# A change to a kernel

A Trainium2 kernel in raw Bass. Each change is traced through the code before it is run; then its result is given, and at the end why.

## The inputs

From the reference program:

~~~python
D_MODEL = 1024
BATCH = 1
SEQ = 1024
DEPTH = 1
D_CONV_A = D_MODEL
D_CONV_B = D_MODEL
K_SHORT = 3
K_CONF = 31
D_IN = 3 * D_CONV_A + 2 * D_CONV_B + 2 * D_MODEL
N_GROUPS = 4
EXPERTS_PER_GROUP = 8
N_EXPERTS = N_GROUPS * EXPERTS_PER_GROUP
TOP_K = 2
D_EXPERT = D_MODEL // 2
BLOCK_ROWS = 128
RMS_EPS = 1e-6
LN_EPS = 1e-5
kernel_name = "hybrid_shortconv_conformer_hmoe_block"
_drawn_inputs = setup_inputs
def setup_inputs(seed: int = 0) -> dict:
    key = jax.random.key(seed)
    ks = jax.random.split(key, 24)
    D, L = D_MODEL, DEPTH
    def nrm(k, shape, scale):
        return jax.random.normal(k, shape, jnp.float32) * scale
    return {
        "x": nrm(ks[0], (BATCH, SEQ, D), 1.0),
        "c": nrm(ks[1], (BATCH, D), 1.0),
        "w_ada": nrm(ks[2], (L, D, 6 * D), 0.5 * D ** -0.5),
        "b_ada": nrm(ks[3], (L, 6 * D), 0.02),
        "g_norm1": 1.0 + nrm(ks[4], (L, D), 0.05),
        "w_in": nrm(ks[5], (L, D, D_IN), D ** -0.5),
        "conv_a": nrm(ks[6], (L, K_SHORT, D_CONV_A), K_SHORT ** -0.5),
        "w_a_out": nrm(ks[7], (L, D_CONV_A, D), D_CONV_A ** -0.5),
        "conv_b": nrm(ks[8], (L, K_CONF, D_CONV_B), K_CONF ** -0.5),
        "b_conv_b": nrm(ks[9], (L, D_CONV_B), 0.02),
        "ln_conv_g": 1.0 + nrm(ks[10], (L, D_CONV_B), 0.05),
        "ln_conv_b": nrm(ks[11], (L, D_CONV_B), 0.02),
        "w_b_out": nrm(ks[12], (L, D_CONV_B, D), D_CONV_B ** -0.5),
        "w_o": nrm(ks[13], (L, D, D), D ** -0.5),
        "g_norm2": 1.0 + nrm(ks[14], (L, D), 0.05),
        "w_router_g": nrm(ks[15], (L, D, N_GROUPS), D ** -0.5),
        "b_router_g": nrm(ks[16], (L, N_GROUPS), 0.01),
        "w_router_e": nrm(ks[17], (L, D, N_EXPERTS), D ** -0.5),
        "b_router_e": nrm(ks[18], (L, N_EXPERTS), 0.01),
        "w_gate": nrm(ks[19], (L, N_EXPERTS, D, D_EXPERT), D ** -0.5),
        "w_up": nrm(ks[20], (L, N_EXPERTS, D, D_EXPERT), D ** -0.5),
        "w_down": nrm(ks[21], (L, N_EXPERTS, D_EXPERT, D), D_EXPERT ** -0.5),
        "g_final": 1.0 + nrm(ks[22], (D,), 0.05),
    }
def setup_inputs(seed=0):
    import zlib
    import numpy as np
    out = dict(_drawn_inputs(seed))
    spreads = {}
    factors = {'b_conv_b': 8.0,
     'ln_conv_g': 6.513,
     'ln_conv_b': 8.0,
     'g_norm2': 3.245,
     'b_router_g': 8.0,
     'b_router_e': 6.962}
    for name, (base, spread) in spreads.items():
        noise = np.random.default_rng([zlib.crc32(name.encode()), seed]).standard_normal(out[name].shape)
        drawn = base * np.exp(spread * noise) if base else spread * noise
        out[name] = __import__('jax').numpy.asarray(drawn.astype(out[name].dtype))
    for name, factor in factors.items():
        out[name] = (out[name] * factor).astype(out[name].dtype)
    return out
~~~

## The kernel

This version passes the check below. Parts that the changes do not touch are left out, as marked.

~~~python
from contextlib import ExitStack
import numpy as np
import concourse.bass as bass
from concourse import mybir
F32 = mybir.dt.float32
F32R = mybir.dt.float32r
I32 = mybir.dt.int32
ALU = mybir.AluOpType
ACT = mybir.ActivationFunctionType
AX_X = mybir.AxisListType.X
P = 128
RMS_EPS = 1e-6
LN_EPS = 1e-5
NEG = -3.0e38
KINDS = ["conf_gate", "conf_value", "short_c", "short_x", "short_b", "gate_a", "gate_b"]
W_IN_GROUP = {"short_b": 0, "short_c": 1, "short_x": 2, "conf_value": 3, "conf_gate": 4, "gate_a": 5, "gate_b": 6}
NK = len(KINDS)
W_SLOT = [0, 1, 2, 0, 1, 2, 1]
# ... lines 19 to 21 left out
PS_SLOT = [0, 1, 2, 3, 0, 1, 2]
ROW_CONV_A, ROW_BIAS_B, ROW_LN_G, ROW_LN_B, ROW_G1, ROW_SH, ROW_SC, ROW_C = 31, 34, 35, 36, 37, 38, 39, 40
N_ROWS = 41
CREDIT_SLAB = NK
CREDIT_ACT_EVAC = 4
CREDIT_DVE_EVAC = 3
# ... lines 28 to 31 left out
def slab_turn(n):
    j = n - 8 * NK
    slot = j % 3
    before = [8 * NK - 4, 8 * NK - 1, 8 * NK - 2][j] if j < 3 else n - 3
    return slot, 8 * W_PER_ROUND[slot] + j // 3, before
def encoder_block(nc, x, c, w_ada, b_ada, g_norm1, w_in, conv_a, w_a_out, conv_b, b_conv_b, ln_g, ln_b,
                  w_b_out, w_o, g_norm2, w_rg, b_rg, w_re, b_re, w_gate, w_up, w_down, g_final, out):
    S, D = x.shape
    KT = D // P
    NT = S // P
    H = S // 2
    KB, KA = conv_b.shape[0], conv_a.shape[0]
    PAD_B, PAD_A = KB // 2, KA // 2
# ... lines 45 to 47 left out
    F = w_gate.shape[2]
    FT = F // P
    PAIRS = 2 * S
    NBLK = PAIRS // P + NE
    NR = NG + NE
    assert D == S == 1024 and KT == 8 and NT == 8 and F == 512 and NBLK % 2 == 0
    with ExitStack() as ctx:
        base = (nc.sbuf_base + 63) // 64 * 64
        def at(name, offset, shape, dtype):
            return nc.alloc_sbuf_tensor_at(name, shape, dtype, offset=base + offset)
        T4 = 4 * D
        oA, oAl, oB, oBl = 0, 8 * T4, 16 * T4, 24 * T4
        oW = 32 * T4
        oS = oW + 9 * T4
        oR = oS + 4 * T4
        oM = oR + 4 * T4
        A_hi = at("A_hi", oA, [P, KT, S], F32R)
        A_lo = at("A_lo", oAl, [P, KT, S], F32R)
        B_hi = at("B_hi", oB, [P, KT, S], F32R)
        B_lo = at("B_lo", oBl, [P, KT, S], F32R)
        xn = at("xn", oB, [P, NT, D], F32)
        xnT = at("xnT", oAl, [P, KT, S], F32)
        conf = at("conf", oB, [P, KT * S], F32)
        conf_sq = at("conf_sq", oBl, [P, KT, S], F32)
        prow = at("prow", oBl, [P, D], F32)
        macc1 = at("macc1", oBl + T4, [P, 2, D], F32)
# ... lines 74 to 79 stand in the diff
        conv_acc_b = at("conv_acc_b", oBl + 4 * T4 + 32, [P, S], F32)
        gate_st = at("gate_st", oBl + 5 * T4 + 32, [P, 2, S], F32)
        w_raw = at("w_raw", oW, [P, 3, KT * P], F32)
        w_hi = at("w_hi", oW + 3 * T4, [P, 3, KT * P], F32R)
        w_lo = at("w_lo", oW + 6 * T4, [P, 3, KT * P], F32R)
        stream = at("stream", oS, [P, 4, D], F32)
        rows = at("rows", oR, [P, 4, D], F32)
# ... lines 87 to 95 left out
        s1 = at("s1", oM, [P, S], F32)
        s2 = small("s2", [P, S])
        ident = small("ident", [P, P])
        ones = small("ones", [P, P])
        mean_w = small("mean_w", [P, P])
        cols = small("cols", [P, KT, N_ROWS])
# ... lines 102 to 110 left out
        h2 = at("h2", oW + T4, [P, 2, D], F32)
        w_r = at("w_r", oW + 3 * T4, [P, KT, NR], F32)
        b_r = at("b_r", oW + 3 * T4 + 2048, [P, NR], F32)
        logits = at("logits", oW + 3 * T4 + 4096, [P, NT, NR], F32)
        tri = at("tri", oW + 3 * T4 + 8192, [P, P], F32)
        onesr = ones
        ro = [oW + 3 * T4 + 8192 + 512]
# ... lines 118 to 181 left out
        ps = ctx.enter_context(nc.psum_tensor("ps", [P, 4, S], F32))
# ... lines 183 to 189 left out
        def sem(name):
            return ctx.enter_context(nc.semaphore(name))
# ... lines 192 to 194 left out
        st_free = [sem(f"stream_free{i}") for i in range(4)]
        wr_full = [sem(f"w_raw_full{i}") for i in range(3)]
        w_hi_done, w_lo_done, pe_slab = sem("w_hi_done"), sem("w_lo_done"), sem("pe_slab")
        act_evac, dve_evac = sem("act_evac"), sem("dve_evac")
# ... lines 199 to 201 left out
        s_ssq, s_rstd, s_xn, s_xT, s_xTev = sem("ssq"), sem("rstd_x"), sem("xn_ready"), sem("xT_ps"), sem("xnT_ready")
        s_macc, s_modc, s_h, s_hhi, s_hlo = sem("macc1_ready"), sem("modc_ps"), sem("h_f32"), sem("h_hi"), sem("h_lo")
        sp_a, sp_g = sem("short_spilled"), [sem("gate_a_spilled"), sem("gate_b_spilled")]
        s_ahi, s_alo = sem("short_hi"), sem("short_lo")
        s_conf, s_mean, s_cent, s_sq, s_var = sem("conf_ready"), sem("mean_ps"), sem("centred"), sem("squared"), sem("var_ps")
        s_ln, s_lsig, s_sw, s_bhi, s_blo = sem("ln_t"), sem("ln_sig"), sem("swish"), sem("conf_hi"), sem("conf_lo")
# ... lines 208 to 225 left out
        ht_ps, ht_hi, ht_lo = sem("hT_ps"), sem("hT_hi_done"), sem("hT_lo_done")
        y_ev, y_st, h2_free, p_step, p_copy, moe_done = sem("y_evac"), sem("y_stored"), sem("h2_free"), sem("pool_step"), sem("pool_copy"), sem("moe_done")
        f_ssq, f_out, f_st = sem("f_ssq"), sem("f_out"), [sem(f"f_stored{i}") for i in range(4)]
        a_free, g_free, y_free = sem("short_free"), [sem("gate_a_free"), sem("gate_b_free")], sem("y_free")
        dve_held = sem("dve_held")
        x_full = [sem(f"x_full{i}") for i in range(NT)]
        s_a1, s_hp = sem("modulation_columns"), sem("h_f32_odd")
# ... lines 233 to 240 stand in the diff
        M_GA = M_A + KT
        M_GB = M_GA + KT
        M_G2 = M_GB + 2 * KT
        M_WO = M_G2 + 1
        M_XR = M_WO + KT
        def tile(m):
            return stream[:, m % 4, :]
        def load_tile(sp, m, src):
            if m >= 4:
                sp.wait_ge(st_free[m % 4], m // 4)
            sp.dma_start(tile(m), src).then_inc(st_full[m % 4], 16)
        def wait_tile(eng, m):
            eng.wait_ge(st_full[m % 4], 16 * (m // 4 + 1))
        def slab_in(kind, ch):
            col = W_IN_GROUP[kind] * D
            return w_in[:, bass.ds(ch * P + col, P)].rearrange("(k p) n -> p k n", p=P)
        def slab_out(n):
            j = n - NK * KT
# ... lines 259 to 262 left out
        def _(sp):
            def held(s, value):
                sp.wait_ge(s, value)
                sp.sem_inc(sp_step, 1)
            for src, r, n in ((conv_b, 0, KB), (conv_a, ROW_CONV_A, KA), (b_conv_b, ROW_BIAS_B, 1), (ln_g, ROW_LN_G, 1),
                              (ln_b, ROW_LN_B, 1), (g_norm1, ROW_G1, 1), (b_ada[0:2], ROW_SH, 2), (c, ROW_C, 1)):
                sp.dma_start(prow[r:r + n, :], src).then_inc(s_par, 16)
# ... lines 270 to 276 left out
            with sp.Fori(0, KT) as ch:
                for kind in range(NK):
                    s = W_SLOT[kind]
                    held(w_lo_done, ch * NK + (kind - W_BACK[kind] + 1 + CREDIT_SLAB))
                    sp.dma_start(raw3[:, s], slab_in(KINDS[kind], ch)).then_inc(wr_full[s], 16)
                    if kind in (0, 2, 4, 5):
                        q = (0, 2, 4, 5).index(kind)
                        held(st_free[q], ch + M_ADA2 // 4)
                        sp.dma_start(stream[:, q, :], w_ada[bass.ds(ch * P, P), (2 + q) * D:(3 + q) * D]).then_inc(st_full[q], 16)
            def load_slab(n):
                slot, _, before = slab_turn(n)
                sp.wait_ge(w_lo_done, before + 1 + CREDIT_SLAB)
                sp.dma_start(raw3[:, slot], slab_out(n)).then_inc(wr_full[slot], 16)
            n0 = NK * KT
# ... lines 291 to 309 left out
            for i in range(NT):
                load_tile(sp, M_XR + i, x[i * P:(i + 1) * P, :])
                if i == 0:
                    sp.wait_ge(pe_slab, n0 + 2 * KT + CREDIT_SLAB)
# ... lines 314 to 317 left out
            def load_gu(q, e):
                for part, w in ((0, w_gate), (1, w_up)):
                    dst = e_raw[:, q, part * D:(part + 1) * D].rearrange("p (k n) -> p k n", k=2)
                    src = w[bass.ds(e, 1), 2 * q * P:2 * (q + 1) * P, :].rearrange("a (p k) n -> p (a k) n", p=P)
                    sp.dma_start(dst, src).then_inc(e_full[q], 16)
            def load_down(q, e):
                src = w_down[bass.ds(e, 1), 2 * q * P:2 * (q + 1) * P, :].rearrange("a (k p) n -> p (a k) n", p=P)
                sp.dma_start(e_raw[:, 4 + q, :].rearrange("p (k n) -> p k n", k=2), src).then_inc(e_full[4 + q], 16)
# ... lines 326 to 338 left out
            with sp.Fori(0, NBLK) as b:
                with sp.If(b + 1 < n_blk):
# ... lines 341 to 345 left out
                    with sp.If(n_blk < b + 3):
                        for q in range(4):
                            sp.wait_ge(gu_lo, b * 4 + (4 + q + 1))
                            sp.sem_inc(e_full[q], 32)
                    e_down = expert_of(b + 1)
                    for q in range(2):
                        held(d_lo, b * 2 + (q + 1))
# ... lines 353 to 364 left out
        def _(pool):
            g = nc.gpsimd
            steps = [0]
            def step(ins):
                steps[0] += 1
                ins.then_inc(s_fill, 1)
                pool.wait_ge(s_fill, steps[0])
            def held(s, value):
                pool.wait_ge(s, value)
                pool.sem_inc(p_step, 1)
            g.memset(ones[:], 1.0)
            g.memset(mean_w[:], 1.0 / D)
            step(g.memset(ident[:], 0.0))
            step(g.affine_select(out=ident[:], in_=ident[:], compare_op=ALU.not_equal, fill=1.0, base=0,
                                 pattern=[[-1, P]], channel_multiplier=1))
            g.memset(rows[:], 0.0).then_inc(s_const, 1)
            pool.wait_ge(s_const, 1)
            pool.wait_ge(s_a1, 1)
            for k in range(1, KT, 2):
                if k >= 3:
# ... lines 385 to 391 stand in the diff
                    held(act_evac, ch * 4 + (3 + q + CREDIT_ACT_EVAC))
                    pool.dma_start(d_g[q][bass.ds(ch * P, P), :], gate_st[:, q, :]).then_inc(sp_g[q], 16)
# ... lines 394 to 399 stand in the diff
                pool.wait_ge(sp_ma, 16 * (j + 1))
                pool.sem_inc(st_free[(M_GA + j) % 4], 1)
            pool.wait_ge(pe_slab, NK * KT + 2 * KT + CREDIT_SLAB)
            pool.wait_ge(w_lo_done, NK * KT + 2 * KT + CREDIT_SLAB)
            step(g.affine_select(out=tri[:], in_=ones[:], compare_op=ALU.is_gt, fill=0.0, base=0,
                                 pattern=[[1, P]], channel_multiplier=-1))
# ... lines 406 to 414 left out
            pool.sem_inc(s_const, 1)
            for i in range(NT):
# ... lines 417 to 421 left out
                pool.sem_inc(st_free[(M_XR + i) % 4], 1)
                pool.wait_ge(sp_h2, 16 * (i + 1))
                pool.sem_inc(h2_free, 1)
# ... lines 425 to 427 left out
            def gather(slot, blk, n_copied):
                g.tensor_copy(g_idx[:, slot:slot + 1], idx_all[:, bass.ds(blk, 1)]).then_inc(p_copy, 1)
                held(p_copy, n_copied)
                g.indirect_dma_start(xg[:, slot, :], None, d_h2, bass.IndirectOffsetOnAxis(ap=g_idx[:, slot:slot + 1], axis=0),
                                     bounds_check=S - 1, oob_is_err=False).then_inc(xg_full[slot], 16)
            def scatter(rows_ap, idx_ap):
                g.indirect_dma_start(d_x1, bass.IndirectOffsetOnAxis(ap=idx_ap, axis=0), rows_ap, None,
                                     bounds_check=S - 1, oob_is_err=False, compute_op=ALU.add).then_inc(y_st, 16)
# ... lines 436 to 446 left out
            with pool.Fori(0, NBLK // 2 - 1) as pair:
                for s in range(2):
                    b = pair * 2 + (2 + s)
                    with pool.If(b < n_blk):
                        held(t_done, b + 1)
                        gather(s, b + 2, b * 2 + 2)
                        g.tensor_copy(s_idx[:, 1 - s:2 - s], idx_all[:, bass.ds(b - 1, 1)]).then_inc(p_copy, 1)
                        held(p_copy, b * 2 + 3)
                        pool.wait_ge(y_st, b * 16 - 16)
                        pool.sem_inc(y_free, 1)
                        held(y_ev, b + CREDIT_Y)
                        scatter(y_sb[:, 1 - s, :], s_idx[:, 1 - s:2 - s])
            g.tensor_copy(s_last[:], idx_all[:, bass.ds(n_blk - 1, 1)]).then_inc(p_copy, 1)
            held(p_copy, n_blk * 2 + 2)
            n_before = pool.value_load(tab[0:1, NBLK + 1:NBLK + 2], min_val=PAIRS // P - 1, max_val=NBLK - 2)
            pool.wait_ge(y_st, n_before * 16)
            held(y_ev, n_blk + CREDIT_Y)
            scatter(y_last[:], s_last[:])
            pool.wait_ge(y_st, n_blk * 16)
            pool.sem_inc(moe_done, 1)
        @block.scalar
        def _(act):
# ... lines 469 to 473 left out
            a.activation(sig_c[:], cols[:, :, ROW_C], ACT.Sigmoid).then_inc(s_sigc, 1)
            for i in range(NT):
# ... lines 476 to 479 left out
                a.activation(xn[:, i, :], xn[:, i, :], ACT.Copy, scale=rstd[:, i:i + 1]).then_inc(s_xn, 1)
            act.sem_inc(act_evac, CREDIT_ACT_EVAC)
            for q in range(2):
                act.sem_inc(g_free[q], CREDIT_FREE)
            def split(n, slot, full, before):
                act.wait_ge(wr_full[slot], full)
                act.wait_ge(pe_slab, before)
                a.copy(w_hi[:, slot, :], w_raw[:, slot, :]).then_inc(w_hi_done, 1)
            act.wait_ge(s_cols, 2)
            for kind in range(2):
                split(kind, W_SLOT[kind], 16, CREDIT_SLAB)
# ... lines 491 to 497 stand in the diff
                    n_done = ch * NK + (kind + 1 + CREDIT_SLAB)
                    if name == "conf_gate":
                        act.wait_ge(dve_evac, ch * 3 + (1 - 3 + CREDIT_DVE_EVAC))
                        act.wait_ge(pe_slab, n_done)
                        a.activation(sig_v[:], src, ACT.Sigmoid).then_inc(act_evac, 1)
                    if name == "short_c":
# ... lines 504 to 509 stand in the diff
                        act.wait_ge(pe_slab, n_done)
                        a.activation(gate_st[:, q, :], src, ACT.Sigmoid).then_inc(act_evac, 1)
                    k2, over = (kind + 2) % NK, (kind + 2) // NK
# ... lines 513 to 536 stand in the diff
                    for spilled in (sp_a, sp_g[0], sp_g[1]):
                        act.wait_ge(spilled, 16 * KT)
# ... lines 539 to 550 stand in the diff
                split2(n0 + KT + j + 2)
                if j == 1:
                    for q, slot in ((GT1, 2), (SH2, 3)):
                        act.wait_ge(s_bc, q + 1)
                        a.copy(rows[:, q, :], ps[:, slot, :]).then_inc(s_bcev, 1)
                if j == 3:
                    act.wait_ge(s_bc, 4)
                    a.copy(rows[:, GT2, :], ps[:, 3, :]).then_inc(s_bcev, 1)
            for k in range(KT):
                wait_tile(act, M_WO + k)
                act.wait_ge(pe_slab, n0 + 2 * KT + CREDIT_SLAB)
                a.copy(B_hi[:, k, :], tile(M_WO + k)).then_inc(s_ohi, 1)
            def h2_copy(i):
# ... lines 564 to 566 left out
                a.copy(s2[:], ps[:, 2, :]).then_inc(s_h2Tc, 1)
# ... lines 568 to 578 left out
            a.activation(act_warm[:], ident[:, 0:1], ACT.Sigmoid).then_inc(s_warm, 1)
            def gu_split(q, full, before):
                act.wait_ge(e_full[q], full)
                if before is not None:
                    act.wait_ge(gu_used, before)
                a.copy(e_hi[:, q, :], e_raw[:, q, :]).then_inc(gu_hi, 1)
            def d_split(q, full, before):
                act.wait_ge(e_full[4 + q], full)
                if before is not None:
                    act.wait_ge(d_used, before)
                a.copy(e_hi[:, 4 + q, :], e_raw[:, 4 + q, :]).then_inc(d_hi, 1)
            def x_hi(slot, value):
                act.wait_ge(t_done, value)
                a.copy(xT_hi[:, slot, :], ps[:, 2, :]).then_inc(xThi, 1)
            def h_hi(value):
                act.wait_ge(ht_ps, value)
                a.copy(hT_hi[:].rearrange("p f n -> p (f n)"), ps[:, 3, 0:F]).then_inc(ht_hi, 1)
            def gate(par, value, before):
# ... lines 597 to 599 left out
                a.activation(sg[:], ps[:, par, 0:F], ACT.Sigmoid).then_inc(sgd, 1)
# ... lines 601 to 631 left out
        def _(dve):
            v = nc.vector
            steps = [0]
            def step(ins):
                steps[0] += 1
                ins.then_inc(dv, 1)
                dve.wait_ge(dv, steps[0])
            def held(s, value):
                dve.wait_ge(s, value)
                dve.sem_inc(dve_held, 1)
            dve.wait_ge(s_parT, 1)
            v.tensor_copy(cols[:], ps[:, 2, 0:KT * N_ROWS]).then_inc(s_cols, 1)
# ... lines 644 to 646 left out
            dve.sem_inc(dve_evac, CREDIT_DVE_EVAC)
            dve.sem_inc(w_lo_done, CREDIT_SLAB)
            dve.sem_inc(a_free, CREDIT_FREE)
            dve.sem_inc(s_cols, 1)
            def split(slot, n_hi):
                dve.wait_ge(w_hi_done, n_hi)
                v.tensor_tensor(w_lo[:, slot, :], w_raw[:, slot, :], w_hi[:, slot, :].bitcast(F32), ALU.subtract).then_inc(w_lo_done, 1)
            def rms(stage, i):
                n = stage * NT + i + 1
                m, r, t = msq[:, i:i + 1], rstd[:, i:i + 1], newt[:, i:i + 1]
                v.tensor_scalar(m, ss[:, i:i + 1], 1.0 / D, RMS_EPS, ALU.mult, ALU.add).then_inc(s_msq, 1)
# ... lines 658 to 663 left out
            def xT_evac(i):
                dve.wait_ge(s_xT, i + 1)
                v.tensor_copy(xnT[:, :, i * P:(i + 1) * P], ps[:, i % 2, :].rearrange("p (k n) -> p k n", k=KT)).then_inc(s_xTev, 1)
            for i in range(NT):
# ... lines 668 to 671 left out
                for q in range(2):
                    m = M_ADA1 + 2 * i + q
                    wait_tile(dve, m)
                    if i == 0:
                        ins = v.tensor_scalar(macc1[:, q, :], tile(m), cols[:, i, ROW_C:ROW_C + 1], None, ALU.mult)
                    else:
                        ins = v.scalar_tensor_tensor(macc1[:, q, :], tile(m), cols[:, i, ROW_C:ROW_C + 1], macc1[:, q, :],
                                                     ALU.mult, ALU.add)
                    step(ins)
                    dve.sem_inc(st_free[m % 4], 1)
            dve.sem_inc(s_macc, 1)
            xT_evac(NT - 1)
            for kind in range(2):
                split(W_SLOT[kind], kind + 1)
            dve.wait_ge(s_modc, 1)
            step(v.tensor_tensor(modc[:], ps[:, 3, 0:2 * KT].rearrange("p (q k) -> p q k", q=2),
                                 cols[:, :, ROW_SH:ROW_SC + 1].rearrange("p k q -> p q k"), ALU.add))
            step(v.scalar_tensor_tensor(a1[:], modc[:, 1, :], 1.0, cols[:, :, ROW_G1], ALU.add, ALU.mult))
            dve.sem_inc(s_a1, 1)
# ... lines 691 to 695 left out
            def h_even(k):
                if k >= 2:
                    dve.wait_ge(s_hlo, k - 1)
                v.tensor_scalar(hsc[:, 0, :], xnT[:, k, :], a1[:, k:k + 1], modc[:, 0, k:k + 1], ALU.mult, ALU.add).then_inc(s_h, 1)
            h_even(0)
            for k in range(KT):
                if k % 2 == 0:
                    dve.wait_ge(s_h, k // 2 + 1)
                else:
                    dve.wait_ge(s_hp, k // 2 + 1)
                dve.wait_ge(s_hhi, k + 1)
                v.tensor_tensor(A_lo[:, k, :], hsc[:, k % 2, :], A_hi[:, k, :].bitcast(F32), ALU.subtract).then_inc(s_hlo, 1)
                if k % 2 == 0 and k + 2 < KT:
# ... lines 709 to 716 stand in the diff
                    ins.then_inc(dvl, 1)
                    dve.wait_ge(dvl, ch * N_STEPS + count[0])
                for kind in range(NK):
                    name = KINDS[kind]
                    src = ps[:, PS_SLOT[kind], :]
                    n_done = ch * NK + (kind + 1 + CREDIT_SLAB)
                    if kind == 0:
                        lstep(v.tensor_copy(colc[:], cols[:, bass.ds(ch, 1), :].rearrange("p a n -> p (a n)")))
                    if name == "conf_value":
                        dve.wait_ge(act_evac, ch * 4 + (1 + CREDIT_ACT_EVAC))
                        dve.wait_ge(pe_slab, n_done)
                        v.tensor_tensor(glu[:, PAD_B:PAD_B + S], src, sig_v[:], ALU.mult).then_inc(dve_evac, 1)
                        dve.wait_ge(dve_evac, ch * 3 + (1 + CREDIT_DVE_EVAC))
                    if name == "short_x":
                        dve.wait_ge(act_evac, ch * 4 + (2 + CREDIT_ACT_EVAC))
                        dve.wait_ge(pe_slab, n_done)
                        v.tensor_tensor(cx[:, PAD_A:PAD_A + S], src, c_sb[:], ALU.mult).then_inc(dve_evac, 1)
                        dve.wait_ge(dve_evac, ch * 3 + (2 + CREDIT_DVE_EVAC))
                        dve.wait_ge(a_free, ch + CREDIT_FREE)
                        for t in range(KA):
                            w = colc[:, ROW_CONV_A + t:ROW_CONV_A + t + 1]
                            if t == 0:
                                lstep(v.tensor_scalar(conv_acc_a[:], cx[:, t:t + S], w, None, ALU.mult))
                            else:
                                lstep(v.scalar_tensor_tensor(conv_acc_a[:], cx[:, t:t + S], w, conv_acc_a[:], ALU.mult, ALU.add))
                    if name == "short_b":
                        dve.wait_ge(pe_slab, n_done)
                        v.tensor_tensor(conv_acc_a[:], src, conv_acc_a[:], ALU.mult).then_inc(dve_evac, 1)
                    k2 = (kind + 2) % NK
                    split(W_SLOT[k2], ch * NK + (kind + 3))
                    if kind in (0, 2, 4, 6):
                        q = kind // 2
                        dve.wait_ge(st_full[q], ch * 16 + 16 * (M_ADA2 // 4 + 1))
# ... lines 750 to 772 stand in the diff
            def ln_t(k):
# ... lines 774 to 789 stand in the diff
                v.tensor_tensor(tile(M_GA + j), ps[:, j % 2, :], tile(M_GA + j), ALU.mult).then_inc(s_ma, 1)
                split2(n0 + j + 2)
                if j == 1:
                    dve.wait_ge(s_mean, 1)
# ... lines 794 to 800 stand in the diff
                    dve.wait_ge(s_lnv, 1)
# ... lines 802 to 813 stand in the diff
                wait_tile(dve, mg)
                step(v.tensor_tensor(s1[:], ps[:, j % 2, :], tile(mg), ALU.mult))
                dve.sem_inc(ev2, 1)
                dve.sem_inc(st_free[mg % 4], 1)
                wait_tile(dve, mm)
                if j >= 1:
                    dve.wait_ge(s_mlo, j)
                else:
                    dve.wait_ge(s_blo, KT)
                v.tensor_tensor(s2[:], s1[:], tile(mm), ALU.add).then_inc(s_m, 1)
                dve.wait_ge(s_m, j + 1)
                dve.sem_inc(st_free[mm % 4], 1)
                dve.wait_ge(s_mhi, j + 1)
                v.tensor_tensor(A_lo[:, j, :], s2[:], A_hi[:, j, :].bitcast(F32), ALU.subtract).then_inc(s_mlo, 1)
                split2(n0 + KT + j + 2)
                if j == 3:
                    dve.wait_ge(s_bc, A2 + 1)
                    step(v.tensor_copy(rows[:, A2, :], ps[:, 2, :]))
                    dve.sem_inc(s_bcdv, 1)
            wait_tile(dve, M_G2)
            step(v.scalar_tensor_tensor(rows[:, A2, :], rows[:, A2, :], 1.0, tile(M_G2), ALU.add, ALU.mult))
            dve.sem_inc(st_free[M_G2 % 4], 1)
            for k in range(KT):
                dve.wait_ge(s_ohi, k + 1)
                v.tensor_tensor(B_lo[:, k, :], tile(M_WO + k), B_hi[:, k, :].bitcast(F32), ALU.subtract).then_inc(s_olo, 1)
                dve.wait_ge(s_olo, k + 1)
                dve.sem_inc(st_free[(M_WO + k) % 4], 1)
            dve.wait_ge(s_bcev, 3)
            def logits_evac(i):
                dve.wait_ge(s_lg, i + 1)
                dve.wait_ge(s_wr_in, 64)
                v.tensor_tensor(logits[:, i, :], ps[:, 3, 0:NR], b_r[:], ALU.add).then_inc(s_lgev, 1)
            for i in range(NT):
                xt = tile(M_XR + i)
                dve.wait_ge(pe_o, i + 1)
                step(v.tensor_tensor(s1[:], ps[:, i % 2, :], rows[:, GT1, :], ALU.mult))
                dve.sem_inc(ev2, 1)
                wait_tile(dve, M_XR + i)
                v.tensor_tensor(xt, s1[:], xt, ALU.add).then_inc(s_x1, 1)
# ... lines 853 to 861 left out
                v.tensor_tensor(hh, hh, rows[:, SH2, :], ALU.add).then_inc(s_h2, 1)
# ... lines 863 to 880 left out
            dve.sem_inc(s_e, 1)
# ... lines 882 to 954 left out
            def x_lo(slot, value):
                dve.wait_ge(xThi, value)
                v.tensor_tensor(xT_lo[:, slot, :], ps[:, 2, :], xT_hi[:, slot, :].bitcast(F32), ALU.subtract).then_inc(xTlo, 1)
# ... lines 958 to 962 left out
            def h_lo(value):
                dve.wait_ge(ht_hi, value)
                v.tensor_tensor(hT_lo[:].rearrange("p f n -> p (f n)"), ps[:, 3, 0:F],
                                hT_hi[:].rearrange("p f n -> p (f n)").bitcast(F32), ALU.subtract).then_inc(ht_lo, 1)
            def y_out(dst, blk, used):
                dve.wait_ge(d_used, used)
                v.scalar_tensor_tensor(dst, ps[:, 3, :], w_all[:, bass.ds(blk, 1)], rows[:, GT2, :], ALU.mult, ALU.mult).then_inc(y_ev, 1)
# ... lines 970 to 1008 left out
        def _(pe):
            t = nc.tensor
            def three(dst, st_hi, st_lo, mv_hi, mv_lo, first, last):
                t.matmul(dst, st_hi, mv_hi, start=first, stop=False)
                t.matmul(dst, st_hi, mv_lo, start=False, stop=False)
                return t.matmul(dst, st_lo, mv_hi, start=False, stop=last)
            pe.sem_inc(pe_slab, CREDIT_SLAB)
            pe.wait_ge(s_fill, 2)
            pe.wait_ge(s_par, 16 * 8)
            for k in range(KT):
                last = t.transpose(ps[:, 2, k * N_ROWS:(k + 1) * N_ROWS], prow[0:N_ROWS, k * P:(k + 1) * P], ident[0:N_ROWS, 0:N_ROWS])
            last.then_inc(s_parT, 1)
            for i in range(NT):
                pe.wait_ge(s_xn, i + 1)
                if i >= 2:
                    pe.wait_ge(s_xTev, i - 1)
                for k in range(KT):
                    last = t.transpose(ps[:, i % 2, k * P:(k + 1) * P], xn[:, i, k * P:(k + 1) * P], ident[:])
                last.then_inc(s_xT, 1)
            pe.wait_ge(s_macc, 1)
            pe.wait_ge(s_const, 1)
            for q in range(2):
# ... lines 1031 to 1037 stand in the diff
                    for h in range(2):
# ... lines 1039 to 1074 stand in the diff
                last.then_inc(s_bc, 1)
            for j in range(KT):
                slot, _, _ = slab_turn(n0 + KT + j)
                pe.wait_ge(w_lo_done, n0 + KT + j + 1 + CREDIT_SLAB)
                if j < 2:
                    pe.wait_ge(s_ma, KT - 1 + j)
                else:
                    pe.wait_ge(ev2, j - 1)
                for k in range(KT):
                    if j == 0:
                        pe.wait_ge(s_blo, k + 1)
                    for h in range(2):
                        ch_ = slice(h * H, (h + 1) * H)
                        last = three(ps[:, j % 2, ch_], w_hi[:, slot, k * P:(k + 1) * P], w_lo[:, slot, k * P:(k + 1) * P],
                                     B_hi[:, k, ch_], B_lo[:, k, ch_], k == 0, k == KT - 1)
                last.then_inc(pe_slab, 1)
# ... lines 1091 to 1097 left out
            def h2_transpose(i):
# ... lines 1099 to 1103 left out
                for k in range(KT):
                    last = t.transpose(ps[:, 2, k * P:(k + 1) * P], h2[:, i % 2, k * P:(k + 1) * P], ident[:])
                last.then_inc(s_h2T, 1)
            def router(i):
# ... lines 1108 to 1113 left out
                for k in range(KT):
                    last = t.matmul(ps[:, 3, 0:NR], s2[:, k * P:(k + 1) * P], w_r[:, k, :], start=(k == 0), stop=(k == KT - 1))
                last.then_inc(s_lg, 1)
            pe.wait_ge(s_mlo, KT)
            for i in range(NT):
                pe.wait_ge(ev2, KT - 1 + i)
                for k in range(KT):
                    if i == 0:
                        pe.wait_ge(s_olo, k + 1)
                    for h in range(2):
                        ch_ = slice(h * H, (h + 1) * H)
                        last = three(ps[:, i % 2, ch_], A_hi[:, k, i * P:(i + 1) * P], A_lo[:, k, i * P:(i + 1) * P],
                                     B_hi[:, k, ch_], B_lo[:, k, ch_], k == 0, k == KT - 1)
                last.then_inc(pe_o, 1)
# ... lines 1128 to 1141 left out
            t.matmul(ps[0:NE, 3, H:H + 1], tri_i[0:NE, 0:NE], nb_e[:], start=True, stop=True).then_inc(s_pend, 1)
            def inverse(k):
                pe.wait_ge(s_ohr, k + 1)
                for i in range(NT):
                    last = t.matmul(ps[:, 2, 0:2 * NBLK], oh_r[:, k, i, :], inv_b[:, k, i].rearrange("p c b -> p (c b)"),
# ... lines 1147 to 1153 left out
            def rows_transpose(slot):
                for k in range(KT):
                    pair_k = xg[:, slot, k // 2 * 2 * P:(k // 2 + 1) * 2 * P].rearrange("t (p w) -> t w p", w=2)
                    cols_k = pair_k[:, k % 2, :]
                    last = t.transpose(ps[:, 2, k * P:(k + 1) * P], cols_k, ident[:])
                last.then_inc(t_done, 1)
            def hidden_transpose():
                for f in range(FT):
                    last = t.transpose(ps[:, 3, f * P:(f + 1) * P], hid[:, f * P:(f + 1) * P], ident[:])
                last.then_inc(ht_ps, 1)
            def gate_up(q, par, b):
                pe.wait_ge(gu_lo, b * 4 + (q + 1))
                for kk in range(2):
                    k = 2 * q + kk
                    for part in range(2):
                        mv = slice(part * D + kk * F, part * D + (kk + 1) * F)
                        last = three(ps[:, par, part * F:(part + 1) * F], xT_hi[:, par, k * P:(k + 1) * P], xT_lo[:, par, k * P:(k + 1) * P],
                                     e_hi[:, q, mv], e_lo[:, q, mv], k == 0, k == KT - 1)
                last.then_inc(gu_used, 1)
            def down(q, value):
                pe.wait_ge(d_lo, value)
                for kk in range(2):
                    f = 2 * q + kk
                    for h in range(2):
                        ch_ = slice(kk * D + h * H, kk * D + (h + 1) * H)
                        last = three(ps[:, 3, h * H:(h + 1) * H], hT_hi[:, f, :], hT_lo[:, f, :],
# ... lines 1180 to 1215 left out
def kernel(**inputs):
# ... lines 1217 to 1230 left out
    S, D = arrays["in_x_dram"].shape
# ... lines 1232 to 1235 left out
~~~

## The check

Each version is built for the chip and then run in the instruction-level simulator with its race detector on. The run must end, and the outputs must be finite and agree with the reference within bounds. A version can fail by a data race, a semaphore race, a deadlock, NaN or inf, wrong values, a read of memory that it has not written, or a refusal by the build. The simulator fills memory that was never written with NaN and refuses most reads of bytes that still belong to an earlier tile.

## Change 1, to the kernel above

~~~diff
--- before.py
+++ after.py
@@ -74,6 +74,9 @@
         hsc = at("hsc", oBl + 6 * T4, [P, 2, S], F32)
         junk0 = at("junk0", oBl + 5 * T4, [P, D], F32)
         sig_v = at("sig_v", oBl, [P, S], F32)
+        conf_sum = at("conf_sum", oBl, [P, S], F32)
+        ln_sig1 = at("ln_sig1", oBl + 7 * T4, [P, S], F32)
+        ln_sw0 = at("ln_sw0", oBl + 6 * T4, [P, S], F32)
         c_sb = at("c_sb", oBl + T4, [P, S], F32)
         cx = at("cx", oBl + 2 * T4, [P, S + 2 * PAD_A], F32)
         conv_acc_a = at("conv_acc_a", oBl + 3 * T4 + 32, [P, S], F32)
@@ -233,8 +236,10 @@
         sp_step = sem("sync_step")
         s_msq, s_root = sem("mean_square"), sem("root")
         s_lnv, s_lnr = sem("ln_var"), sem("ln_root")
+        s_lastk, s_csum, s_sqs = sem("last_slab_k"), sem("conf_sum"), sem("squares_summed")
         s_warm = sem("act_table")
         block = ctx.enter_context(nc.Block())
+        LN_STEPS = {4: [0, 1], 5: [2, 3, 4], 6: [5, 6, 7]}
         M_ADA1 = 0
         M_ADA2 = M_ADA1 + 2 * KT
         M_A = M_ADA2 + 4 * KT
@@ -385,7 +390,10 @@
                     pool.wait_ge(s_hlo, k - 1)
                 g.tensor_scalar(hsc[:, 1, :], xnT[:, k, :], a1[:, k:k + 1], modc[:, 0, k:k + 1], ALU.mult, ALU.add).then_inc(s_hp, 1)
             pool.wait_ge(s_cols, 2)
-            with pool.Fori(0, KT) as ch:
+            pool.wait_ge(s_xT, NT)
+            running = conf[:, (KT - 1) * S:KT * S]
+            g.memset(running, 0.0).then_inc(s_csum, 1)
+            def channel(ch):
                 held(dve_evac, ch * 3 + (3 + CREDIT_DVE_EVAC))
                 pool.dma_start(d_a[bass.ds(ch * P, P), :], conv_acc_a[:]).then_inc(sp_a, 16)
                 for q in range(2):
@@ -394,6 +402,15 @@
                 for spilled, free in ((sp_a, a_free), (sp_g[0], g_free[0]), (sp_g[1], g_free[1])):
                     pool.wait_ge(spilled, ch * 16 + 16)
                     pool.sem_inc(free, 1)
+            with pool.Fori(0, KT - 1) as ch:
+                channel(ch)
+                held(s_conf, ch + 1)
+                pool.wait_ge(s_csum, ch + 1)
+                g.tensor_tensor(running, running, conf[:, bass.ds(ch * S, S)], ALU.add).then_inc(s_csum, 1)
+            pool.wait_ge(dve_evac, (KT - 1) * 3 + 1 + CREDIT_DVE_EVAC)
+            pool.wait_ge(s_csum, KT)
+            g.tensor_copy(conf_sum[:], running).then_inc(s_csum, 1)
+            channel(KT - 1)
             for j in range(KT):
                 pool.wait_ge(s_ma, j + 1)
                 pool.dma_start(d_ma[j * P:(j + 1) * P, :], tile(M_GA + j)).then_inc(sp_ma, 16)
@@ -491,7 +508,7 @@
             act.wait_ge(s_a1, 1)
             for k in range(KT):
                 a.activation(A_hi[:, k, :], xnT[:, k, :], ACT.Identity, scale=a1[:, k:k + 1], bias=modc[:, 0, k:k + 1]).then_inc(s_hhi, 1)
-            with act.Fori(0, KT) as ch:
+            def channel(ch, last):
                 for kind in range(NK):
                     name = KINDS[kind]
                     src = ps[:, PS_SLOT[kind], :]
@@ -504,6 +521,14 @@
                         act.wait_ge(dve_evac, ch * 3 + (2 - 3 + CREDIT_DVE_EVAC))
                         act.wait_ge(pe_slab, n_done)
                         a.copy(c_sb[:], src).then_inc(act_evac, 1)
+                    if last and kind == NK - 1:
+                        for k in range(KT):
+                            wait_tile(act, M_A + k)
+                            if k < KT - 1:
+                                act.wait_ge(s_lastk, k + 1)
+                            else:
+                                act.wait_ge(pe_slab, n_done)
+                            a.copy(A_hi[:, k, :], tile(M_A + k)).then_inc(s_ahi, 1)
                     if name in ("gate_a", "gate_b"):
                         q = 0 if name == "gate_a" else 1
                         act.wait_ge(g_free[q], ch + CREDIT_FREE)
@@ -513,24 +538,26 @@
                     s = W_SLOT[k2]
                     split(None, s, ch * (16 * W_PER_ROUND[s]) + 16 * (over * W_PER_ROUND[s] + W_TURN[k2] + 1),
                           ch * NK + (kind + 2 - W_BACK[k2] + 1 + CREDIT_SLAB))
+            with act.Fori(0, KT - 1) as ch:
+                channel(ch, False)
+            channel(KT - 1, True)
             n0 = NK * KT
-            for k in range(KT):
-                wait_tile(act, M_A + k)
-                act.wait_ge(pe_slab, n0 + CREDIT_SLAB)
-                a.copy(A_hi[:, k, :], tile(M_A + k)).then_inc(s_ahi, 1)
             def split2(n):
                 if n < n0 + 2 * KT:
                     slot, turn, before = slab_turn(n)
                     split(n, slot, 16 * (turn + 1), before + 1 + CREDIT_SLAB)
             def swish_in(k):
+                u = conf[:, k * S:(k + 1) * S]
+                g_col, b_col = cols[:, k, ROW_LN_G:ROW_LN_G + 1], cols[:, k, ROW_LN_B:ROW_LN_B + 1]
                 act.wait_ge(s_ln, k + 1)
-                if k >= 1:
-                    act.wait_ge(s_sw, k)
-                a.activation(s1[:], conf[:, k * S:(k + 1) * S], ACT.Sigmoid, scale=cols[:, k, ROW_LN_G:ROW_LN_G + 1],
-                             bias=cols[:, k, ROW_LN_B:ROW_LN_B + 1]).then_inc(s_lsig, 1)
+                if k >= 2:
+                    act.wait_ge(s_sw, k - 1)
+                a.activation((ln_sig1 if k % 2 else s1)[:], u, ACT.Sigmoid, scale=g_col, bias=b_col).then_inc(s_lsig, 1)
+                act.wait_ge(s_lsig, 2 * k + 1)
+                a.activation(u, u, ACT.Identity, scale=g_col, bias=b_col).then_inc(s_lsig, 1)
             def conf_hi(k):
                 act.wait_ge(s_sw, k + 1)
-                a.copy(B_hi[:, k, :], s2[:]).then_inc(s_bhi, 1)
+                a.copy(B_hi[:, k, :], (s2 if k % 2 else ln_sw0)[:]).then_inc(s_bhi, 1)
             for j in range(KT):
                 split2(n0 + j + 2)
                 if j == 1:
@@ -539,12 +566,14 @@
                     for k in range(KT):
                         act.wait_ge(s_cent, k + 1)
                         a.activation(conf_sq[:, k, :], conf[:, k * S:(k + 1) * S], ACT.Square).then_inc(s_sq, 1)
-                if j == 4:
+                if j == 3:
                     act.wait_ge(s_lnv, 1)
                     a.activation(s1[:], ps[:, 3, :], ACT.Sqrt).then_inc(s_lnr, 1)
-                for k in {4: [0, 1], 5: [2, 3], 6: [4, 5], 7: [6, 7]}.get(j, []):
+                for k in LN_STEPS.get(j, []):
                     swish_in(k)
-                    conf_hi(k)
+                    if k >= 1:
+                        conf_hi(k - 1)
+            conf_hi(KT - 1)
             for j in range(KT):
                 act.wait_ge(s_m, j + 1)
                 a.copy(A_hi[:, j, :], s2[:]).then_inc(s_mhi, 1)
@@ -709,8 +738,9 @@
                     h_even(k + 2)
             dve.wait_ge(s_rows_in, 16)
             TAPS = {1: range(0, 5), 2: range(5, 11), 3: range(11, 15), 4: range(15, 21), 5: range(21, 26), 6: range(26, KB)}
+            LAST_TAPS = {1: range(0, 5), 2: range(5, 11), 3: range(11, 15), 6: range(15, KB)}
             N_STEPS = 1 + 4 + KB - 1 + KA
-            with dve.Fori(0, KT) as ch:
+            def channel(ch, last):
                 count = [0]
                 def lstep(ins):
                     count[0] += 1
@@ -750,23 +780,29 @@
                         lstep(v.scalar_tensor_tensor(rows[:, q, :], stream[:, q, :], colc[:, ROW_C:ROW_C + 1], rows[:, q, :],
                                                      ALU.mult, ALU.add))
                         dve.sem_inc(st_free[q], 1)
-                    for t in TAPS.get(kind, []):
+                    if last and kind == NK - 1:
+                        for k in range(KT):
+                            dve.wait_ge(s_ahi, k + 1)
+                            v.tensor_tensor(A_lo[:, k, :], tile(M_A + k), A_hi[:, k, :].bitcast(F32), ALU.subtract).then_inc(s_alo, 1)
+                            dve.wait_ge(s_alo, k + 1)
+                            dve.sem_inc(st_free[(M_A + k) % 4], 1)
+                    for t in (LAST_TAPS if last else TAPS).get(kind, []):
                         w = colc[:, t:t + 1]
                         if t == 0:
                             lstep(v.tensor_scalar(conv_acc_b[:], glu[:, t:t + S], w, colc[:, ROW_BIAS_B:ROW_BIAS_B + 1], ALU.mult, ALU.add))
                         elif t < KB - 1:
                             lstep(v.scalar_tensor_tensor(conv_acc_b[:], glu[:, t:t + S], w, conv_acc_b[:], ALU.mult, ALU.add))
                         else:
+                            if last:
+                                dve.wait_ge(s_csum, KT + 1)
                             v.scalar_tensor_tensor(conf[:, bass.ds(ch * S, S)], glu[:, t:t + S], w, conv_acc_b[:],
                                                    ALU.mult, ALU.add).then_inc(s_conf, 1)
                             held(s_conf, ch + 1)
                 assert count[0] == N_STEPS, count
+            with dve.Fori(0, KT - 1) as ch:
+                channel(ch, False)
+            channel(KT - 1, True)
             n0 = NK * KT
-            for k in range(KT):
-                dve.wait_ge(s_ahi, k + 1)
-                v.tensor_tensor(A_lo[:, k, :], tile(M_A + k), A_hi[:, k, :].bitcast(F32), ALU.subtract).then_inc(s_alo, 1)
-                dve.wait_ge(s_alo, k + 1)
-                dve.sem_inc(st_free[(M_A + k) % 4], 1)
             def split2(n):
                 if n < n0 + 2 * KT:
                     split(slab_turn(n)[0], n + 1)
@@ -774,16 +810,23 @@
                 u = conf[:, k * S:(k + 1) * S]
                 v.tensor_tensor(u, ps[:, 3, :], u, ALU.mult).then_inc(s_ln, 1)
             def swish(k):
-                u = conf[:, k * S:(k + 1) * S]
-                dve.wait_ge(s_lsig, k + 1)
-                step(v.tensor_scalar(u, u, cols[:, k, ROW_LN_G:ROW_LN_G + 1], cols[:, k, ROW_LN_B:ROW_LN_B + 1], ALU.mult, ALU.add))
+                dve.wait_ge(s_lsig, 2 * k + 2)
+                if k >= 2:
+                    dve.wait_ge(s_blo, k - 1)
+                v.tensor_tensor((s2 if k % 2 else ln_sw0)[:], conf[:, k * S:(k + 1) * S], (ln_sig1 if k % 2 else s1)[:],
+                                ALU.mult).then_inc(s_sw, 1)
                 if k >= 1:
-                    dve.wait_ge(s_blo, k)
-                v.tensor_tensor(s2[:], u, s1[:], ALU.mult).then_inc(s_sw, 1)
-                if k + 1 < KT:
-                    ln_t(k + 1)
+                    conf_lo(k - 1)
+                if k + 2 < KT:
+                    ln_t(k + 2)
+            def conf_lo(k):
                 dve.wait_ge(s_bhi, k + 1)
-                v.tensor_tensor(B_lo[:, k, :], s2[:], B_hi[:, k, :].bitcast(F32), ALU.subtract).then_inc(s_blo, 1)
+                v.tensor_tensor(B_lo[:, k, :], (s2 if k % 2 else ln_sw0)[:], B_hi[:, k, :].bitcast(F32), ALU.subtract).then_inc(s_blo, 1)
+            def add_squares(k, other, ready, n):
+                dve.wait_ge(s_sq, ready)
+                if n:
+                    dve.wait_ge(s_sqs, n)
+                v.tensor_tensor(conf_sq[:, k, :], conf_sq[:, k, :], conf_sq[:, other, :], ALU.add).then_inc(s_sqs, 1)
             for j in range(KT):
                 dve.wait_ge(pe_slab, n0 + j + 1 + CREDIT_SLAB)
                 wait_tile(dve, M_GA + j)
@@ -794,7 +837,15 @@
                     for k in range(KT):
                         u = conf[:, k * S:(k + 1) * S]
                         v.scalar_tensor_tensor(u, ps[:, 2, :], -1.0, u, ALU.mult, ALU.add).then_inc(s_cent, 1)
-                if j == 4:
+                        if k == 3:
+                            add_squares(0, 1, 2, 0)
+                        if k == 5:
+                            add_squares(2, 3, 4, 0)
+                    add_squares(0, 2, 4, 2)
+                    add_squares(4, 5, 6, 0)
+                    add_squares(6, 7, 8, 0)
+                    add_squares(4, 6, 8, 5)
+                if j == 3:
                     dve.wait_ge(s_cent, KT)
                     dve.wait_ge(s_var, 1)
                     v.tensor_scalar(ps[:, 3, :], ps[:, 3, :], LN_EPS, None, ALU.add).then_inc(s_lnv, 1)
@@ -802,12 +853,14 @@
                     dve.wait_ge(s_lnr, 1)
                     step(v.reciprocal(s1[:], s1[:]))
                     step(v.tensor_tensor(s2[:], s1[:], s1[:], ALU.mult))
-                    step(v.tensor_tensor(s2[:], s2[:], ps[:, 3, :], ALU.mult))
-                    step(v.tensor_scalar(s2[:], s2[:], -0.5, 1.5, ALU.mult, ALU.add))
-                    step(v.tensor_tensor(ps[:, 3, :], s1[:], s2[:], ALU.mult))
+                    step(v.scalar_tensor_tensor(s2[:], s2[:], -0.5, ps[:, 3, :], ALU.mult, ALU.mult))
+                    step(v.scalar_tensor_tensor(ps[:, 3, :], s2[:], 1.5, s1[:], ALU.add, ALU.mult))
                     ln_t(0)
-                for k in {4: [0, 1], 5: [2, 3], 6: [4, 5], 7: [6, 7]}.get(j, []):
+                    ln_t(1)
+                for k in LN_STEPS.get(j, []):
                     swish(k)
+                if j == 6:
+                    conf_lo(KT - 1)
             for j in range(KT):
                 mg, mm = M_GB + 2 * j, M_GB + 2 * j + 1
                 dve.wait_ge(pe_slab, n0 + KT + j + 1 + CREDIT_SLAB)
@@ -1031,7 +1084,7 @@
                 for k in range(KT):
                     last = t.matmul(ps[:, 3, q * KT + k:q * KT + k + 1], macc1[:, q, k * P:(k + 1) * P], ones[:, 0:1], start=True, stop=True)
             last.then_inc(s_modc, 1)
-            def slab_product(slot, dst, k_ready=None):
+            def slab_product(slot, dst, k_ready=None, k_done=None, between=None):
                 for k in range(KT):
                     if k_ready is not None:
                         pe.wait_ge(k_ready, k + 1)
@@ -1039,36 +1092,51 @@
                         cols_h = slice(h * H, (h + 1) * H)
                         last = three(dst[:, cols_h], w_hi[:, slot, k * P:(k + 1) * P], w_lo[:, slot, k * P:(k + 1) * P],
                                      A_hi[:, k, cols_h], A_lo[:, k, cols_h], k == 0, k == KT - 1)
+                    if k_done is not None and k < KT - 1:
+                        last.then_inc(k_done, 1)
+                    if between is not None and between[0] == k:
+                        between[1]()
                 return last
             PS_FREE = {
                 0: (dve_evac, 3, CREDIT_DVE_EVAC + 0), 1: (act_evac, 4, CREDIT_ACT_EVAC - 1), 2: (act_evac, 4, CREDIT_ACT_EVAC + 0),
                 3: (dve_evac, 3, CREDIT_DVE_EVAC - 1), 4: (act_evac, 4, CREDIT_ACT_EVAC + 1), 5: (dve_evac, 3, CREDIT_DVE_EVAC + 1),
                 6: (act_evac, 4, CREDIT_ACT_EVAC + 2)}
-            with pe.Fori(0, KT) as ch:
+            def channel(ch, last):
                 for kind in range(NK):
                     s, per, off = PS_FREE[kind]
                     pe.wait_ge(s, ch * per + off)
                     pe.wait_ge(w_lo_done, ch * NK + (kind + 1 + CREDIT_SLAB))
-                    slab_product(W_SLOT[kind], ps[:, PS_SLOT[kind], :], s_hlo if kind == 0 else None).then_inc(pe_slab, 1)
+                    slab_product(W_SLOT[kind], ps[:, PS_SLOT[kind], :], s_hlo if kind == 0 else None,
+                                 s_lastk if last and kind == NK - 1 else None).then_inc(pe_slab, 1)
+            with pe.Fori(0, KT - 1) as ch:
+                channel(ch, False)
+            channel(KT - 1, True)
             n0 = NK * KT
-            def statistic(dst, src, ready, done):
-                for k in range(KT):
-                    pe.wait_ge(ready, k + 1)
+            def statistic(dst, parts, done):
+                for n, part in enumerate(parts):
                     for h in range(2):
-                        last = t.matmul(dst[:, h * H:(h + 1) * H], mean_w[:], src(k, h), start=(k == 0), stop=(k == KT - 1))
+                        last = t.matmul(dst[:, h * H:(h + 1) * H], mean_w[:], part[:, h * H:(h + 1) * H],
+                                        start=(n == 0), stop=(n == len(parts) - 1))
                 last.then_inc(done, 1)
-            pe.wait_ge(act_evac, CREDIT_ACT_EVAC + 4 * KT)
+            def mean():
+                pe.wait_ge(act_evac, CREDIT_ACT_EVAC + 4 * KT)
+                pe.wait_ge(s_csum, KT + 1)
+                pe.wait_ge(s_conf, KT)
+                statistic(ps[:, 2, :], [conf_sum[:], conf[:, (KT - 1) * S:KT * S]], s_mean)
+            def variance():
+                pe.wait_ge(s_sqs, 6)
+                statistic(ps[:, 3, :], [conf_sq[:, 0, :], conf_sq[:, 4, :]], s_var)
             pe.wait_ge(dve_evac, CREDIT_DVE_EVAC + 3 * KT)
             for j in range(KT):
                 slot, _, _ = slab_turn(n0 + j)
                 pe.wait_ge(w_lo_done, n0 + j + 1 + CREDIT_SLAB)
+                if j == 1:
+                    pe.wait_ge(act_evac, CREDIT_ACT_EVAC + 4 * KT - 1)
                 if j >= 2:
                     pe.wait_ge(s_ma, j - 1)
-                slab_product(slot, ps[:, j % 2, :], s_alo if j == 0 else None).then_inc(pe_slab, 1)
+                slab_product(slot, ps[:, j % 2, :], s_alo if j == 0 else None, None, (5, variance) if j == 3 else None).then_inc(pe_slab, 1)
                 if j == 1:
-                    statistic(ps[:, 2, :], lambda k, h: conf[:, k * S + h * H:k * S + (h + 1) * H], s_conf, s_mean)
-                if j == 4:
-                    statistic(ps[:, 3, :], lambda k, h: conf_sq[:, k, h * H:(h + 1) * H], s_sq, s_var)
+                    mean()
             def rows_sum(q, slot):
                 for h in range(2):
                     last = t.matmul(ps[:, slot, h * H:(h + 1) * H], ones[:], rows[:, q, h * H:(h + 1) * H], start=True, stop=True)
~~~

### Trace

1. Hunks in order.
- Allocations: `conf_sum` at `oBl` (the bytes of `sig_v`), `ln_sig1` at slot 7 and `ln_sw0` at slot 6 of `oBl`.
- Semaphores: `s_lastk`, `s_csum`, `s_sqs`; table `LN_STEPS`.
- Pool: zeroes `running` (= `conf` row 7), adds rows 0 to 6, copies to `conf_sum`; channel 7 is peeled.
- Act: channel 7 peeled; the eight `A_hi` copies move into kind 6 of it. `swish_in` gains an Identity, `s_lsig` counts two per k, buffers alternate.
- Act and DVE: Sqrt moves from j 4 to j 3.
- DVE: channel 7 peeled with `LAST_TAPS`; the eight `A_lo` subtractions move into kind 6 of it. Squares are summed pairwise and the rsqrt chain is shortened; `swish` and `conf_lo` are separated.
- PE: per-k `s_lastk`, peeled channel, mean from two parts, variance inside slab j 3 after k 5, banks of `ps` slots 2 and 3.

2. Pool running sum. `g.memset(running, 0.0)` touches `xn` row 7; `pool.wait_ge(s_xT, NT)` puts it after the last transpose read. `s_csum` is 1 after the memset, and the add of trip ch waits for ch+1: trip 0 for 1, trip 3 for 4, trip 6 for 7, leaving 8. The copy waits for 8 = `KT` and makes it 9. `held(s_conf, ch + 1)` orders each row's write. Does `conf_sum` overwrite a live `sig_v`? The wait is dve_evac ≥ 7*3+1+3 = 25, the evacuation of conf_value in channel 7, the last reader of `sig_v`. Closed. DVE writes row 7 only after `s_csum` ≥ 9, so the accumulator has been read by then.

3. Tap counts. `LAST_TAPS` covers 0-4, 5-10, 11-14 and 15-30: 31 taps, the same as `TAPS`, so `count[0] == N_STEPS` still holds.

4. PE releasing A. For k < 7, `last.then_inc(k_done, 1)` comes from the last matmul that reads `A_hi[k]` and `A_lo[k]`. For k = 7 act waits for pe_slab ≥ 7*7+7+7 = 63 = n0 + 7. TensorE matmuls complete in program order, as the Trainium skill's TensorE page states, so `s_lastk` ≥ k+1 releases row k.

5. Where do act's copies of `A_hi` get their tiles? `M_A` = 16 + 32 = 48. Row k is tile 48+k in stream slot k. `wait_tile(act, 51)` (k = 3) needs `st_full[3]` ≥ 16*(12+1) = 208. Slot 3 gets 4 loads in the ADA1 part and 8 in the channel loop, 12*16 = 192. The thirteenth is tile 51, and `load_tile` holds it with `sp.wait_ge(st_free[3], 12)`.

6. Who brings `st_free[3]` to 12? ADA1 gives 4 (tiles 3, 7, 11, 15). Each channel gives one for q = 3, at DVE kind 6. After channels 0 to 6 the value is 11. The twelfth is the `dve.sem_inc(st_free[q], 1)` of channel 7, kind 6. The lines that issue the `M_A` loads are left out, but a load into slot 3 before that increment would overwrite w_ada data that DVE has yet to read, and the printed `load_tile` forbids it.

7. What stands before that increment on DVE? In the loop body the order is `k2 = (kind + 2) % NK`, then `split(W_SLOT[k2], ch * NK + (kind + 3))`, then `if kind in (0, 2, 4, 6)` with the ADA step and the `st_free` increment, then the new `A_lo` block. For ch 7, kind 6 the split waits for `w_hi_done` ≥ 49 + 9 = 58.

8. Who brings `w_hi_done` to 58? Act's splits before the loop give 2, consistent with DVE's first waits of 1 and 2, so there is no credit. Channels 0 to 6 give 49, making 51. Kinds 0 to 5 of channel 7 give 6, making 57. The 58th is act's `split(None, s, ...)` at kind 6 of channel 7. In act's new body that kind runs `if last and kind == NK - 1: for k in range(KT)` first, then the gate_b sigmoid, then the split. The 58th increment therefore comes after all eight `A_hi` copies.

9. Does this close into a cycle? Act at k = 3 waits for tile 51. SP holds tile 51 for `st_free[3]` = 12. DVE gives that only after its split, which waits for `w_hi_done` = 58. Act gives that only after its k loop. Could another engine raise either one? Pool increments `st_free` only for `M_GA` and `M_XR` tiles, after `s_ma`, which is later DVE work. The printed `w_hi_done` increment is in act's `split`. Both queues issue in order and sit on explicit waits, so nothing passes them.

10. Is k = 3 special? Without the slot 3 issue, k = 4 would stop as well: tile 52 needs `st_free[0]` = 13, and the thirteenth comes from the `A_lo` block of k = 0, again after the blocked DVE split. The old code had no such cycle, since act's kind 6 split of channel 7 preceded its copies, and 58 was reached first.

11. Remaining places, briefly. Bank reuse: slab j 1 waits for act_evac at 4 + 32 - 1, the gate_a sigmoid of channel 7, right for `ps` slot 1. `mean` waits for the full 36 before slot 2. Squares: six adds, and the waits of 2 and 5 cover their producers; `variance` waits for 6.

12. Norm step. `swish_in(k)` reuses its sigmoid buffer after `s_sw` ≥ k-1, so swish(k-2) is done; Identity overwrites u after `s_lsig` ≥ 2k+1. `swish(k)` reuses its output after `s_blo` ≥ k-1. `conf_lo(6)` writes `B_lo` row 6 exactly over `ln_sw0`, element on element, after `s_bhi` ≥ 7. `conf_lo(7)` writes over `ln_sig1` only after `s_bhi` ≥ 8, hence after swish(7). No fault appears, and this code lies behind the stall.

13. Weighing. The cycle of steps 5 to 9 depends on no timing: every schedule stops in channel 7, kind 6, with act, DVE and SP each waiting. PE can finish the slab but gets no new split weights for slab n0+1. No earlier race or refusal was found in channels 0 to 6. The forecast is a deadlock, with act on `st_full[3]` and DVE on `w_hi_done`.

Verdict before the run: it deadlocks (chance of passing: 3 in 100).

### Result

The version deadlocked.

~~~text
DeadlockException: Deadlock detected!
simulate(): machine quiescent with 42 timeline(s) still parked — deadlock:
  core 0 I-1273: parked on SemWait { wait: SyncWait { sync_type: semaphore, id: 109, ant_name: Some("stream_full3"), wait_mode: sem_ge_imm, wait_value: Some(208), wait_reg: None }, receive_overhead_ns: 4 }
  core 0 I-2259: parked on SemWait { wait: SyncWait { sync_type: semaphore, id: 117, ant_name: Some("w_hi_done"), wait_mode: sem_ge_imm, wait_value: Some(58), wait_reg: None }, receive_overhead_ns: 7 }
  core 0 I-323: parked on SemWait { wait: SyncWait { sync_type: semaphore, id: 113, ant_name: Some("stream_free3"), wait_mode: sem_ge_imm, wait_value: Some(12), wait_reg: None }, receive_overhead_ns: 0 }
  core 0 I-4112: parked on SemWait { wait: SyncWait { sync_type: semaphore, id: 141, ant_name: Some("short_lo"), wait_mode: sem_ge_imm, wait_value: Some(1), wait_reg: None }, receive_overhead_ns: 29 }
[cut]
~~~

## Trying a fix

Steps 5 to 9 found it: `stream_full3` 208 is act's wait, `w_hi_done` 58 DVE's, `stream_free3` 12 SP's. A repair can place DVE's last ADA step and `A_lo` block before that split; reordering act instead would give up the early copies.

~~~diff
--- before.py
+++ after.py
@@ -774,5 +774,6 @@
                         v.tensor_tensor(conv_acc_a[:], src, conv_acc_a[:], ALU.mult).then_inc(dve_evac, 1)
                     k2 = (kind + 2) % NK
-                    split(W_SLOT[k2], ch * NK + (kind + 3))
+                    if not (last and kind == NK - 1):
+                        split(W_SLOT[k2], ch * NK + (kind + 3))
                     if kind in (0, 2, 4, 6):
                         q = kind // 2
@@ -787,4 +788,5 @@
                             dve.wait_ge(s_alo, k + 1)
                             dve.sem_inc(st_free[(M_A + k) % 4], 1)
+                        split(W_SLOT[k2], ch * NK + (kind + 3))
                     for t in (LAST_TAPS if last else TAPS).get(kind, []):
                         w = colc[:, t:t + 1]
~~~

The ADA step gives `st_free[3]` its twelfth count, each `A_lo` row frees the next tile, and act reaches its split, so 58 arrives before DVE asks. `N_STEPS` and the split count stay. Slab n0 already has its weights. New risk: `w_lo_done` = 61 now follows the whole block, so a left-out load of slab n0+4 ahead of tile 55 would stall again. The norm step and variance, hidden so far, are the other risk. Chance of passing: 80 in 100.

The patched version passed the check.

The run confirms that the stall is gone and that the norm step and variance behind it pass; the patched version was not run on a chip. The patch cures the fault and gives up no early copy: act's split already stood behind its copies. The forecast's "`w_lo_done` = 61" is false: with `CREDIT_SLAB` = 7, the split of slab `n0+1` brings 65. Its "58 arrives before DVE asks" is not assured either: act raises 58 only after the gate_b sigmoid and its split copy, so DVE may still wait there, but nothing that act needs for 58 stands behind that wait any longer. Its doubt about slab `n0+4` concerned left-out loads.

## Why change 1 failed

The rule, from code and message, is that a wait must not precede the increment its own producer needs. Before the change, act's kind 6 split of channel 7 stood ahead of its copies, and DVE's `A_lo` loop stood after the channel loop, so neither split depended on an `M_A` tile. A chip would hang too: the Trainium skill's page on debugging hangs lists unsatisfiable semaphore waits as a cause. Chip run: not run.

The trace in hindsight. The forecast of a deadlock was right, by the true cause, which steps 5 to 9 decided. Step 5 has one false phrase, "Row k is tile 48+k in stream slot k": the slot is (48 + k) % 4, so rows 4 to 7 return to slots 0 to 3, as step 10 uses correctly. Step 6 rested on left-out lines for the `M_A` loads; SP's parked wait settles that doubt. Step 13 names the missing split weights for slab `n0+1` but omits PE's nearer stop: slab `n0` has its weights (`w_lo_done` is 57 + 7 = 64) and waits for `short_lo`. The pass of the patched version supports the closings in steps 11 and 12.

To carry over. When work that waits is moved ahead of an increment in one engine's queue, as the copies here were moved ahead of the split, follow each of its waits back to the increments that satisfy it, and check that none of them stands, directly or through another engine, behind a wait for the increment that now comes later.
